# A change to a kernel

A Trainium2 kernel in raw Bass. Each change is traced through the code before it is run; then its result is given, and at the end why.

## The inputs

From the reference program:

~~~python
D_MODEL = 1024
BATCH = 1
SEQ = 512
DEPTH = 1
GRID_W = 64
CTX_LEN = 256
D_FF = 2816
MACARON_WEIGHT = 0.5
S5_WIDTH = 512
S5_GROUP = 16
S5_GROUPS = S5_WIDTH // S5_GROUP
S5_STATE = 64
GLA_HEADS = 4
GLA_DK = 64
GLA_DV = 128
GLA_KEY = GLA_HEADS * GLA_DK
GLA_VAL = GLA_HEADS * GLA_DV
GLA_GATE_RANK = 16
GLA_GATE_NORM = 16.0
GLA_CHUNK = 64
N_DIR = 2
N_BRANCH = 2
N_MOD = 9
RMS_EPS = 1e-6
D_IN = S5_WIDTH + 2 * GLA_KEY + 2 * GLA_VAL + N_DIR * GLA_GATE_RANK + N_BRANCH * D_MODEL
kernel_name = 'hybrid_s5_gla_macaron_dit_layer'
f32 = jnp.float32
~~~

The reference program's inputs, by name, type and shape:

~~~text
x: float32 [1, 512, 1024]
c: float32 [1, 1024]
ctx: float32 [1, 256, 1024]
c_ctx: float32 [1024]
ada_w: float32 [1, 1024, 9216]
ada_b: float32 [1, 9216]
ffn1_norm: float32 [1, 1024]
ffn1_w_gate: float32 [1, 1024, 2816]
ffn1_w_up: float32 [1, 1024, 2816]
ffn1_w_down: float32 [1, 2816, 1024]
mix_norm: float32 [1, 1024]
w_in: float32 [1, 1024, 4128]
s5_lambda_re: float32 [1, 2, 32, 64]
s5_lambda_im: float32 [1, 2, 32, 64]
s5_log_dt: float32 [1, 2, 32]
s5_b_re: float32 [1, 2, 32, 64, 16]
s5_b_im: float32 [1, 2, 32, 64, 16]
s5_c_re: float32 [1, 2, 32, 16, 64]
s5_c_im: float32 [1, 2, 32, 16, 64]
s5_d: float32 [1, 512]
s5_glu_w: float32 [1, 512, 512]
s5_glu_b: float32 [1, 512]
s5_out: float32 [1, 512, 1024]
gla_gate_up: float32 [1, 2, 16, 256]
gla_gate_b: float32 [1, 2, 256]
gla_norm: float32 [1, 512]
gla_out: float32 [1, 512, 1024]
w_o: float32 [1, 1024, 1024]
ffn2_norm: float32 [1, 1024]
ffn2_w_gate: float32 [1, 1024, 2816]
ffn2_w_up: float32 [1, 1024, 2816]
ffn2_w_down: float32 [1, 2816, 1024]
final_norm: float32 [1024]
~~~

## The kernel

This version passes the check below. Parts that the changes do not touch are left out, as marked.

~~~python
from contextlib import ExitStack
import math
import numpy as np
import concourse.bass as bass
from concourse import mybir
F32 = mybir.dt.float32
F32R = mybir.dt.float32r
I32 = mybir.dt.int32
ALU = mybir.AluOpType
ACT = mybir.ActivationFunctionType
AX = mybir.AxisListType
P = 128
D = 1024
KD = D // P
FF = 2816
NL, NC = 512, 256
NT = NL + NC
# ... lines 18 to 28 left out
RANK = 16
# ... lines 30 to 34 left out
SEG = 4
# ... lines 36 to 40 left out
class Seg:
    def __init__(self, jobs, tiles, side, late=False):
        self.jobs, self.step = jobs, 2 if side else 1
        self.down0 = 2 * tiles * self.step
        self.count = self.down0 + (2 * KD if late else KD)
    def gu(self, v):
        return self.jobs + v * self.step
    def side(self, v):
        return self.jobs + v * self.step + 1
    def down(self, k):
        return self.jobs + self.down0 + k
    def down_ctx(self, k):
        return self.jobs + self.down0 + KD + k
class Part:
    def __init__(self, reps, tiles, side, late, segs, units, jobs):
        self.reps, self.tiles, self.side, self.segs, self.units, self.jobs = reps, tiles, side, segs, units, jobs
        self.late = late
        self.useg = 2 * tiles + 4
        self.jseg = Seg(0, tiles, side, late).count
def _parts(spec):
    parts, segs, units, jobs = [], 0, 0, 0
    for reps, tiles, side, late in spec:
        p = Part(reps, tiles, side, late, segs, units, jobs)
        parts.append(p)
        segs, units, jobs = segs + reps, units + reps * p.useg, jobs + reps * p.jseg
# ... lines 66 to 83 left out
UNIT, JOB = {}, {}
# ... lines 85 to 105 left out
NADA = 9 * KD
# ... lines 107 to 124 left out
    for name, count, jobs in (("k", 2, JOB["k"]), ("q0", 1, JOB["q0"]), ("glr", 1, JOB["glr"]), ("q1", 1, JOB["q1"]), ("v", 4, JOB["v"]),
                              ("gb", 8, JOB["gb"]), ("ga", 8, JOB["ga"]), ("wo", 4, JOB["wo"])):
# ... lines 127 to 149 left out
def build(nc, a, out):
# ... lines 151 to 172 left out
    h_hi = place("h_hi", [P, KD, NT], F32R)
    h_lo = place("h_lo", [P, KD, NT], F32R)
# ... lines 175 to 179 left out
    mod = place("mod", [P, NADA, 2], F32)
    amul = place("amul", [P, 3, KD, 2], F32)
# ... lines 182 to 194 left out
    act_hi = place("act_hi", [P, SEG, NT], F32R)
    act_lo = place("act_lo", [P, SEG, NT], F32R)
    silu = place("silu", [P, 2, NT], F32)
    gu = place("gu", [P, 2, NT], F32)
# ... lines 199 to 222 left out
    glr = mix("glr", [2 * RANK, NT])
# ... lines 224 to 306 left out
    ps = nc.alloc_psum_tensor("ps", [P, 8, 512], F32)
    def lat(j):
        return ps[:, 2 * (j % 4), :]
    def ctx_(j):
        return ps[:, 2 * (j % 4) + 1, :]
# ... lines 312 to 315 left out
    def turned(c):
        return (lat, ctx_)[c % 2](MJ["yt", c // 2])
# ... lines 318 to 320 left out
        return lat(j)[:, c0:c0 + 2 * KD].rearrange("p (t v) -> p t v", v=2)
    def ada_vec(g, v):
        return ada_acc[:, v + ada_acc0(g), :]
    def ada_late(j):
# ... lines 325 to 330 stand in the diff
        return ctx_(JOB["ffn2"] + 3)[:, c]
    def rstd_half(h):
        return ctx_(JOB["ffn2"] + h)[:, 0:NL // 2]
    def ssq_lat():
        return ctx_(JOB["glr"])
    def ssq_ctx():
        return ctx_(JOB["glr"] + 1)[:, 0:NC]
    def rows_lat():
        return ctx_(JOB["q1"])[:, NC:NC + 4]
    def rows_ctx():
        return ctx_(JOB["q1"])[:, NC + 4:NC + 6]
    def rstd_lat():
        return ctx_(JOB["q0"])
    def rstd_ctx():
        return ctx_(JOB["q1"])[:, 0:NC]
    with ExitStack() as es:
        def sem(name):
            return es.enter_context(nc.semaphore(name))
        job_done = sem("job_done")
        slot_read = [sem(f"slot_read{s}") for s in range(4)]
        w_here = [sem(f"w_here{s}") for s in range(4)]
        w_split = sem("w_split")
# ... lines 353 to 372 left out
        act_hi_ok = sem("act_hi_ok")
        act_lo_ok = sem("act_lo_ok")
# ... lines 375 to 384 left out
        hb_hi_ok = sem("hb_hi_ok")
        hb_ok = sem("hb_ok")
# ... lines 387 to 393 left out
        xnc_ok = sem("xnc_ok")
        hc_hi_ok = sem("hc_hi_ok")
        hc_ok = sem("hc_ok")
# ... lines 397 to 402 stand in the diff
        slot_taken = sem("slot_taken")
        s5_act = sem("s5_act")
        s5_dve = sem("s5_dve")
# ... lines 406 to 446 left out
        block = es.enter_context(nc.Block())
        def wait_read(eng, j):
            if j >= 4:
                eng.wait_ge(slot_read[j % 4], j // 4)
        def was_read(eng, j):
            eng.wait_ge(slot_read[j % 4], j // 4 + 1)
        def is_done(eng, j):
            eng.wait_ge(job_done, j + 1)
# ... lines 455 to 462 left out
        def _(sp):
            def unit(n, src, view):
                s = n % 4 if isinstance(n, int) else None
                sp.wait_ge(w_split, n + 1)
# ... lines 467 to 496 left out
            def ffn(first, pre, parts, with_ada):
# ... lines 498 to 500 left out
                def seg(part, i):
                    tiles = part.tiles
                    u0 = first + part.units
# ... lines 504 to 507 left out
                    for v in range(2 * tiles):
# ... lines 509 to 511 left out
                        sp.wait_ge(w_split, n + (v + 1))
# ... lines 513 to 520 left out
                    for v in range(4):
# ... lines 522 to 525 left out
                        sp.wait_ge(w_split, n + (2 * tiles + v + 1))
# ... lines 527 to 559 left out
            sp.wait_ge(xn_ok, 2 * KD)
# ... lines 561 to 612 left out
            for t in range(4):
                for ready, c in ((out_low, slice(0, 512)), (out_high, slice(512, D))):
                    sp.wait_ge(ready, t + 1)
# ... lines 616 to 618 left out
        def _(pool):
            pool.sem_inc(w_split, 4)
# ... lines 621 to 627 left out
            def parts(s, cols, made):
                pool.tensor_scalar(w_hi[:, s, 0:cols], w_raw[:, s, 0:cols], 1.0, 1.0, ALU.mult, ALU.mult)\
                    .then_inc(hi_made, 1)
                pool.wait_ge(hi_made, made)
                pool.tensor_tensor(w_lo[:, s, 0:cols], w_raw[:, s, 0:cols], w_hi[:, s, 0:cols].bitcast(F32),
                                   ALU.subtract).then_inc(w_split, 1)
# ... lines 634 to 637 left out
            def ffn(units, jobs, parts_, fresh):
                def seg(part, i):
                    js = Seg(jobs + part.jobs, part.tiles, part.side)
                    for v in range(part.useg):
# ... lines 642 to 645 left out
                        else:
# ... lines 647 to 649 left out
                            pool.wait_ge(job_done, i * part.jseg + (user + 1))
# ... lines 651 to 657 left out
            while n < UNIT["ffn2"]:
                if n == UNIT["k"]:
                    pool.wait_ge(h_ok, KD + 3)
# ... lines 661 to 675 left out
        def _(pe):
            def split_mm(terms):
                last = None
                first = True
                for n, term in enumerate(terms):
# ... lines 681 to 688 left out
                    first = False
                return last
            def wv(s, k, c):
                return [w[:, s, 0:k * c].rearrange("p (k c) -> p k c", k=k) for w in (w_hi, w_lo)]
# ... lines 693 to 696 left out
            transpose(lat(JOB["vec"])[:, 0:P], vecs[:, :]).then_inc(job_done, 1)
            for k in range(KD):
# ... lines 699 to 704 left out
                last.then_inc(job_done, 1)
            def row_products(g):
# ... lines 707 to 713 left out
                last.then_inc(job_done, 1)
            def turn_row(g, count):
# ... lines 716 to 721 left out
                last.then_inc(job_done, count)
# ... lines 723 to 729 left out
            transpose(lat(j)[:, DG:2 * DG], lam_in[:, 1, :]).then_inc(job_done, 1)
# ... lines 731 to 736 left out
            last.then_inc(job_done, 1)
# ... lines 738 to 742 left out
            def s5_side(i, v, j):
# ... lines 744 to 761 left out
                last.then_inc(job_done, 1)
# ... lines 763 to 768 left out
            def ada_job(g, j):
                pe.wait_ge(acc_ok, ada_added(g, KD))
                wait_read(pe, j)
                ada_sums(ada_cols(j), g).then_inc(job_done, 1)
            def row_sums(j, n):
# ... lines 774 to 778 left out
                last.then_inc(job_done, 1)
            def norm_sum(j, n):
# ... lines 781 to 786 left out
                last.then_inc(job_done, 1)
# ... lines 788 to 793 left out
            def spread(o, tiles, made):
                pe.wait_ge(*made)
                for c, t in enumerate(tiles):
# ... lines 797 to 804 left out
            def half_spread(h):
                pe.wait_ge(rstd_half_ok[h], 1)
                for t in range(2):
                    last = pe.matmul(rstd_half(h)[:, P * t:P * t + P], root[:, 2 * h + t:2 * h + t + 1].to_broadcast([P, P]), ident[:, :],
                                     start=True, stop=True)
                last.then_inc(spread_half_ok[h], 1)
            def first_jobs(units, jobs):
                def part(v, k, c):
                    wh, wl = wv((units + v) % 4, KD, P)
                    for r, (st, h) in enumerate(((wl, h_hi), (wh, h_lo), (wh, h_hi))):
                        last = pe.matmul(lat(jobs + v)[:, c], st[:, k, :], h[:, k, c], start=(k == 0 and r == 0),
# ... lines 816 to 830 stand in the diff
                        half_spread(1)
                        pe.wait_ge(w_split, units + 7)
                        wait_read(pe, jobs + 2)
                    for k in range(KD):
                        part(2, k, c)
            def ffn(units, jobs, parts, n, norms, act_base):
                two = n == NT
                def seg(part, i):
                    tiles = part.tiles
                    u0 = units + part.units
                    un = i * part.useg + u0
                    js = Seg(jobs + part.jobs, tiles, part.side, part.late)
                    def slot_free(j):
                        pe.wait_ge(slot_read[j % 4], j // 4 + i * (part.jseg // 4))
                    joint = 2 if two and part.segs + i == 0 else 0
# ... lines 846 to 862 stand in the diff
                                first_jobs(un, js.jobs)
                            continue
                        s, j = (u0 + v) % 4, js.gu(v)
                        pe.wait_ge(w_split, un + (v + 5))
                        slot_free(j)
                        nth = part.segs + i
                        g = ada_summed(nth)
                        wh, wl = wv(s, KD, P)
                        terms = []
                        for k in range(KD):
                            if v == 0 and part.segs == 0:
                                terms.append((h_ok, KD * norms + k + 1))
                            if two:
                                mv = [(h_hi[:, k, 384 * q:384 * q + 384], h_lo[:, k, 384 * q:384 * q + 384],
                                       (lat, ctx_)[q](j)[:, 0:384]) for q in range(2)]
                            else:
                                mv = [(h_hi[:, k, 0:NL], h_lo[:, k, 0:NL], lat(j))]
                            terms.append((wh[:, k, :], wl[:, k, :], mv))
# ... lines 881 to 887 left out
                        last.then_inc(job_done, 1)
# ... lines 889 to 891 left out
                    def down_step(e, k):
                        v, q = e // 2, e % 2
                        j = js.down(e)
                        if k == 0:
                            if q == 0:
                                pe.wait_ge(w_split, un + (2 * tiles + v + 5))
                            slot_free(j)
                        wh, wl = wv((u0 + 2 * tiles + v) % 4, tiles, 256)
# ... lines 900 to 906 left out
                        if k == tiles - 1:
                            last.then_inc(job_done, 1)
                    def lat_step(e, k):
                        v, q = e // 2, e % 2
                        j = js.down(e)
                        if k == 0:
                            if q == 0:
                                pe.wait_ge(w_split, un + (2 * tiles + v + 5))
                            slot_free(j)
                        wh, wl = wv((u0 + 2 * tiles + v) % 4, tiles, 256)
                        c = slice(P * q, P * q + P)
                        for r, (st, mv) in enumerate(((wl, act_hi), (wh, act_lo), (wh, act_hi))):
                            last = pe.matmul(lat(j), st[:, k, c], mv[:, k, 0:NL], start=(k == 0 and r == 0),
                                             stop=(k == tiles - 1 and r == 2))
                        if k == tiles - 1:
                            last.then_inc(job_done, 1)
                    def ctx_step(e):
                        j = js.down_ctx(e)
                        slot_free(j)
                        wh, wl = wv((u0 + 2 * tiles + e // 2) % 4, tiles, 256)
                        c = slice(P * (e % 2), P * (e % 2) + P)
                        for k in range(tiles):
                            for r, (st, mv) in enumerate(((wl, act_hi), (wh, act_lo), (wh, act_hi))):
# ... lines 930 to 937 stand in the diff
                    for e in range(4, KD):
                        for k in range(tiles):
                            step(e, k)
                    if part.late:
# ... lines 942 to 945 left out
                        spread(rstd_lat(), range(4), (rstd_ok, 1))
# ... lines 947 to 953 left out
            def tall_terms(name, q, j, toks, c=P):
                n = UNIT[name] + q
                wh, wl = wv(n % 4, KD, c)
                terms = []
                for k in range(KD):
                    mv = [(h_hi[:, k, 0:NL], h_lo[:, k, 0:NL], lat(j)[0:c, :])]
                    if toks == NT:
                        mv.append((h_hi[:, k, NL:NT], h_lo[:, k, NL:NT], ctx_(j)[0:c, 0:NC]))
                    terms.append((wh[:, k, :], wl[:, k, :], mv))
                return terms
            def tall_job(name, q, j, toks, c=P):
                pe.wait_ge(w_split, UNIT[name] + q + 5)
                wait_read(pe, j)
                split_mm(tall_terms(name, q, j, toks, c)).then_inc(job_done, 1)
            def wide_job(name, j, cols, rows):
# ... lines 969 to 971 left out
                for k in range(KD):
                    s = (n + k // 2) % 4
                    if k % 2 == 0:
                        terms.append((w_split, n + k // 2 + 5))
                    mv = [(w_hi[:, s, 512 * (k % 2):512 * (k % 2) + 512], w_lo[:, s, 512 * (k % 2):512 * (k % 2) + 512],
# ... lines 977 to 982 stand in the diff
                    for r, (st, h) in enumerate(((wl, h_hi), (wh, h_lo), (wh, h_hi))):
                        last = pe.matmul(lat(j)[0:c, :], st[:, k, :], h[:, k, 0:NL], start=(k == 0 and r == 0),
                                         stop=(k == KD - 1 and r == 2))
                return last
            def contexts(name, q, j, c):
                wh, wl = wv((UNIT[name] + q) % 4, KD, c)
                for k in range(KD):
                    pe.wait_ge(hc_ok, k + 1)
                    for r, (st, h) in enumerate(((wl, h_hi), (wh, h_lo), (wh, h_hi))):
# ... lines 992 to 1006 stand in the diff
            latents("k", 0, JOB["k"], P, 0, KD)
            spread(rstd_ctx(), range(4, 6), (rstdc_ok, 1))
            pe.wait_ge(w_split, UNIT["k"] + 6)
            wait_read(pe, JOB["k"] + 1)
            latents("k", 1, JOB["k"] + 1, P, 0, KD)
            contexts("glr", 0, JOB["glr"], 2 * RANK)
            for q in range(2):
                contexts("k", q, JOB["k"] + q, P)
            def gate_logits(p):
# ... lines 1016 to 1018 left out
                for q in range(2):
                    last = pe.matmul((lat, ctx_)[q](j)[:, 0:384], gate_up[:, d, P * ti:P * ti + P],
                                     glr[:, 384 * q:384 * q + 384], start=True, stop=True)
                last.then_inc(job_done, 1)
            pe.wait_ge(small_in, 16 * (SMALL + 2))
            was_read(pe, JOB["glr"])
# ... lines 1025 to 1031 left out
            for t in range(6):
# ... lines 1033 to 1036 left out
                last.then_inc(job_done, 1)
            def turn_keys(p):
# ... lines 1039 to 1044 left out
                last.then_inc(job_done, 1)
            def scores(p):
# ... lines 1047 to 1053 left out
                last.then_inc(job_done, 1)
            def key_values(p):
# ... lines 1056 to 1058 left out
                for half in range(2):
# ... lines 1060 to 1070 left out
                    last.then_inc(job_done, 1)
            def readout(p):
                ti = p // 2
                pe.wait_ge(s_ok, p + 1)
                for t in range(4):
# ... lines 1076 to 1090 left out
                    last.then_inc(job_done, 1)
# ... lines 1092 to 1104 left out
            def turn_u(b, j):
# ... lines 1106 to 1112 left out
                last.then_inc(job_done, 1)
            def state_inputs(b, j):
# ... lines 1115 to 1125 left out
                last.then_inc(job_done, 1)
            def turn_o(c, j):
# ... lines 1128 to 1131 left out
                last.then_inc(job_done, 1)
# ... lines 1133 to 1145 left out
            def outputs(b):
# ... lines 1147 to 1157 left out
                last.then_inc(job_done, 1)
            def turn_y(p):
# ... lines 1160 to 1164 left out
                for c in (2 * p, 2 * p + 1):
                    for t in range(CH):
                        last = transpose(turned(c)[:, LCH * t:LCH * t + LCH], y_tok[:, t, P * c:P * c + P])
                    last.then_inc(*((turned_ok, 1) if c % 2 == 0 else (job_done, 1)))
            def out_product(name, i, j, yh, yl, ready=None):
                n = merge_unit(name, i)
                pe.wait_ge(w_split, n + 5)
                wait_read(pe, j)
                wh, wl = wv(n % 4, 4, 256)
# ... lines 1174 to 1179 left out
                split_mm(terms).then_inc(job_done, 1)
# ... lines 1181 to 1194 left out
            def out_job(q, j, c):
                n = UNIT["wo"] + q
                pe.wait_ge(w_split, n + 5)
                wait_read(pe, j)
                wh, wl = wv(n % 4, KD, P)
# ... lines 1200 to 1204 left out
                split_mm(terms).then_inc(job_done, 1)
# ... lines 1206 to 1221 left out
            for t in range(4):
# ... lines 1223 to 1228 left out
                last.then_inc(job_done, 1)
        @block.scalar
        def _(act):
            own = [0]
            def link(ins):
                own[0] += 1
                ins.then_inc(act_own, 1)
# ... lines 1236 to 1263 left out
            for v, row in enumerate((104, 112)):
                ins = act.activation(cs[:, :, v], vt[:, row:row + 8], ACT.Silu)
            ins.then_inc(silu_c, 1)
# ... lines 1267 to 1269 left out
            act.activation(root[:, :], root[:, :], ACT.Sqrt, bias=eps[:, :], scale=1.0 / D).then_inc(root_ok, 1)
# ... lines 1271 to 1279 left out
            def s5_trig():
# ... lines 1281 to 1284 left out
                act.activation(s5t[:, 11, :], s5t[:, 10, :], ACT.Sin, bias=halfpi[:, :], scale=-1.0).then_inc(s5_act, 1)
# ... lines 1286 to 1300 left out
            def norm(q, j, n):
# ... lines 1302 to 1316 left out
                for k in range(KD):
                    act.wait_ge(xn_ok, KD * q + k + 1)
                    act.activation(h_hi[:, k, 0:n], gu[:, k % 2, 0:n], ACT.Identity, bias=mod[:, 24 * q + k, 0:1])\
                        .then_inc(h_hi_ok, 1)
# ... lines 1321 to 1324 left out
            def ffn(jobs, parts, n, act_base):
                def seg(part, i):
                    js = Seg(jobs + part.jobs, part.tiles, part.side)
                    g = ADA_START + part.segs + i
                    for f in range(part.tiles):
# ... lines 1330 to 1333 left out
                        act.wait_ge(job_done, (jg + 1) + i * part.jseg)
# ... lines 1335 to 1338 left out
                        if part.side:
                            j = js.side(2 * f)
                            act.wait_ge(job_done, (j + 1) + i * part.jseg)
                            s5_side(i, f, j)
                            s5_out(i, f, (slot_read[j % 4], (j // 4 + 1) + i * (part.jseg // 4)))
                        dst, src = act_hi[:, f, 0:n], lat(ju)
                        if n == NT:
                            dst, src = dst.rearrange("p (b c) -> p b c", b=2), both(ju, 384)
                        act.wait_ge(gu_ok, i * SEG + (act_base + part.segs * SEG + f + 1))
                        act.activation(dst, src, ACT.Copy).then_inc(act_hi_ok, 1)
                        if n == NT and part.segs == 0 and f == 0:
# ... lines 1350 to 1357 left out
                    for i in range(part.reps):
                        seg(part, i)
            act.wait_ge(xn_ok, KD)
            act.wait_ge(shift_ok, 1)
# ... lines 1362 to 1367 stand in the diff
            act.activation(oms[:, 0:1], eps[:, :], ACT.Sqrt)
            for k in range(KD):
                was_read(act, JOB["norm1"] - 2 * KD + k)
                if k >= 2:
# ... lines 1372 to 1375 left out
            act.activation(root[:, 0:4], rows_lat(), ACT.Sqrt, bias=eps[:, :], scale=1.0 / D).then_inc(root_lat, 1)
# ... lines 1377 to 1380 left out
                act.activation(silu[:, k % 2, NL:NT], x[:, k, NL:NT], ACT.Square).then_inc(sqc_ok, 1)
            act.wait_ge(cols_ok, 2)
            ctx_square(0)
# ... lines 1384 to 1390 stand in the diff
            act.wait_ge(rows_done, 2)
            act.activation(root[:, 4:6], rows_ctx(), ACT.Sqrt, bias=eps[:, :], scale=1.0 / D).then_inc(root_ctx, 1)
            def w_major(t):
# ... lines 1394 to 1396 left out
            def evac_tokens(j, dst, n, rows, scale=1.0):
                is_done(act, j)
                ins = act.activation(w_major(dst[:, 0:NL]), row_major(lat(j)[0:rows, :]), ACT.Copy, scale=scale)
                if n == NT:
                    ins = act.activation(dst[:, NL:NT], ctx_(j)[0:rows, 0:NC], ACT.Copy)
                ins.then_inc(slot_read[j % 4], 1)
            for q in range(2):
                evac_tokens(JOB[f"q{q}"], qt[:, q, :], NL, P, DK ** -0.5)
            for k in range(KD):
                act.wait_ge(xnc_ok, k + 1)
                act.activation(h_hi[:, k, NL:NT], gu[:, k % 2, NL:NT], ACT.Identity, bias=mod[:, 24 + k, 1:2])\
# ... lines 1408 to 1410 left out
            for d in range(2):
                act.dma_start(gate_up[RANK * d:RANK * d + RANK, d, :], a["gla_gate_up"][0, d]).then_inc(small_in, 16)
# ... lines 1413 to 1415 left out
            def softplus(p):
# ... lines 1417 to 1420 left out
                link(act.activation(g[:, :].rearrange("p (b c) -> p b c", b=2), both(GJ["z", p], 384), ACT.Abs,
                                    bias=vt[:, 124 + 2 * (p % 2) + p // 2:125 + 2 * (p % 2) + p // 2]))
                link(act.activation(g[:, :], g[:, :], ACT.Exp, scale=-1.0))
                act.activation(g[:, :], g[:, :], ACT.Ln, bias=ones[:, 0:1]).then_inc(z_a, 1)
# ... lines 1425 to 1495 left out
            for name, b, j in CHUNK_JOBS:
# ... lines 1497 to 1499 left out
                if name == "ut":
                    act.activation(ut[:, 4 * b:4 * b + 4, :], lat(j)[:, 0:4 * NCH].rearrange("p (g c) -> p g c", g=4),
                                   ACT.Copy).then_inc(slot_read[j % 4], 1)
                    if b == 3:
                        act.wait_ge(o_rs, 1)
                        act.activation(oms[:, :], oms[:, :], ACT.Sqrt, bias=eps[:, :], scale=1.0 / DV).then_inc(o_rs, 1)
# ... lines 1506 to 1541 left out
            for c in range(4):
                j = MJ["glu", c]
                is_done(act, j)
                act.activation(lat(j), lat(j), ACT.Sigmoid, bias=vt[:, 120 + c:121 + c]).then_inc(glu_sig, 1)
# ... lines 1546 to 1551 left out
            def wo_square(k):
# ... lines 1553 to 1555 left out
                c = slice(0, NL) if k < 4 else HALF[0]
# ... lines 1557 to 1562 left out
            def root_half(h):
                act.wait_ge(rows_half_ok[h], 1)
                act.activation(root[:, 2 * h:2 * h + 2], rows_half(h), ACT.Sqrt, bias=eps[:, :], scale=1.0 / D)\
                    .then_inc(root_half_ok[h], 1)
# ... lines 1567 to 1573 stand in the diff
                wo_square(k)
            root_half(0)
            act.wait_ge(cols_ok, 3)
            wo_square_b(0)
            wo_square_b(1)
            for k in range(KD):
# ... lines 1580 to 1582 left out
                elif k == 4:
# ... lines 1584 to 1587 left out
            ffn(JOB["ffn2"], PARTS2, NL, FF // P)
            norm(3, JOB["norm3"], NL)
            act.wait_ge(rows_ok, 1)
            for t in range(4):
                j = JOB["out"] + t
                is_done(act, j)
                act.activation(out_sb[:, t, 0:512], ctx_(j), ACT.Copy, scale=root[:, t:t + 1]).then_inc(out_low, 1)
        @block.vector
        def _(dve):
            own = [0]
            def link(ins):
                own[0] += 1
                ins.then_inc(dve_own, 1)
                dve.wait_ge(dve_own, own[0])
            TT, TS, STT = dve.tensor_tensor, dve.tensor_scalar, dve.scalar_tensor_tensor
# ... lines 1603 to 1665 left out
            def s5_link(i, ins):
                s5_n[0] += 1
                ins.then_inc(s5_own, 1)
# ... lines 1669 to 1720 left out
            def ada_add(g, k):
# ... lines 1722 to 1724 left out
                for v in range(ada_vecs(g)):
# ... lines 1726 to 1728 left out
                    else:
                        dve.wait_ge(acc_ok, ada_added(g, k - 1) + v + 1)
                        STT(acc, tile, cs[:, k, v:v + 1], acc, ALU.mult, ALU.add).then_inc(acc_ok, 1)
# ... lines 1732 to 1753 left out
            def norm(q, n):
# ... lines 1755 to 1757 left out
                def xn(k):
                    if k >= 2:
                        dve.wait_ge(h_ok, KD * q + k - 1)
                    for c, v in parts:
                        ins = STT(gu[:, k % 2, c], x[:, k, c], amul[:, q, k, v:v + 1], rstd(j, c), ALU.mult, ALU.mult)
                    ins.then_inc(xn_ok, 1)
                    if k == KD - 1:
                        dve.wait_ge(xn_ok, KD * q + KD)
# ... lines 1766 to 1768 left out
                for k in range(KD):
                    if k + 1 < KD:
                        xn(k + 1)
                    dve.wait_ge(xn_ok, KD * q + k + 1)
                    dve.wait_ge(h_hi_ok, KD * q + k + 1)
                    for c, v in parts:
                        ins = STT(h_lo[:, k, c], gu[:, k % 2, c], mod[:, 24 * q + k, v:v + 1],
                                  h_hi[:, k, c].bitcast(F32), ALU.add, ALU.subtract)
                    ins.then_inc(h_ok, 1)
            def ffn(jobs, parts, n, q, act_base):
                def seg(part, i):
                    tiles = part.tiles
                    js = Seg(jobs + part.jobs, tiles, part.side, part.late)
                    a0 = act_base + part.segs * SEG
                    s5_n[0] = 0
                    def done(j):
                        dve.wait_ge(job_done, (j + 1) + i * part.jseg)
# ... lines 1786 to 1790 left out
                    for f_ in range(tiles):
# ... lines 1792 to 1810 left out
                        STT(up, up, 0.5, sl, ALU.mult, ALU.mult).then_inc(gu_ok, 1)
                        dve.wait_ge(gu_ok, i * SEG + (a0 + f_ + 1))
                        dve.wait_ge(act_hi_ok, i * SEG + (a0 + f_ + 1))
                        TT(lo, up, hi.bitcast(F32), ALU.subtract).then_inc(act_lo_ok, 1)
                        dve.wait_ge(act_lo_ok, i * SEG + (a0 + f_ + 1))
# ... lines 1816 to 1834 left out
                    for k in range(KD):
# ... lines 1836 to 1840 left out
                        ins = STT(x[:, k, 0:NL], lat(j), mod[:, g, 0:1], x[:, k, 0:NL], ALU.mult, ALU.add)
                        if n == NT:
                            ins = STT(x[:, k, NL:NT], ctx_(j)[:, 0:NC], mod[:, g, 1:2], x[:, k, NL:NT],
                                      ALU.mult, ALU.add)
                        ins.then_inc(slot_read[j % 4], 1)
# ... lines 1846 to 1859 left out
            def late_down(js):
                def token(k, c, v, j):
                    is_done(dve, j)
                    STT(x[:, k, c], lat(j)[:, 0:c.stop - c.start], mod[:, 16 + k, v:v + 1], x[:, k, c], ALU.mult, ALU.add)\
                        .then_inc(slot_read[j % 4], 1)
                scale_cols(1, 80)
                for k in range(KD):
                    token(k, slice(0, NL), 0, js.down(k))
# ... lines 1868 to 1870 left out
                for k in range(4):
                    token(k, slice(NL, NT), 1, js.down_ctx(k))
                dve.wait_ge(root_lat, 1)
                dve.reciprocal(root[:, 0:4], root[:, 0:4]).then_inc(rstd_ok, 1)
                token(4, slice(NL, NT), 1, js.down_ctx(4))
                dve.wait_ge(spread_done, 1)
                dve.wait_ge(cols_ok, 2)
                mixer_scaled(0)
# ... lines 1879 to 1886 stand in the diff
                    dve.tensor_copy(part, sq).then_inc(done, 1)
                else:
                    dve.wait_ge(done, k)
                    TT(part if k + 1 < KD else whole, part, sq, ALU.add).then_inc(done, 1)
            def lat_add(k):
                square_sum(k, ssq_lat(), ssq[:, 0:NL], silu[:, k % 2, 0:NL], sq_ok, ssq_ok)
            def ctx_add(k):
                square_sum(k, ssq_ctx(), ssq[:, NL:NT], silu[:, k % 2, NL:NT], sqc_ok, ssqc_ok)
# ... lines 1895 to 1908 stand in the diff
                    mixer_low(k)
                ctx_add(KD - 1)
                dve.wait_ge(root_ctx, 1)
                dve.reciprocal(root[:, 4:6], root[:, 4:6]).then_inc(rstdc_ok, 1)
                c = slice(NL, NT)
                dve.wait_ge(spread_done, 2)
                def xn_ctx(k):
                    if k >= 2:
                        dve.wait_ge(hc_ok, k - 1)
                    STT(gu[:, k % 2, c], x[:, k, c], amul[:, 1, k, 1:2], rstd_ctx(), ALU.mult, ALU.mult).then_inc(xnc_ok, 1)
                xn_ctx(0)
                for k in range(KD):
# ... lines 1921 to 1924 left out
                    STT(h_lo[:, k, c], gu[:, k % 2, c], mod[:, 24 + k, 1:2], h_hi[:, k, c].bitcast(F32),
                        ALU.add, ALU.subtract).then_inc(hc_ok, 1)
            def scaled_tile(k, j):
                for c, v in ((slice(0, NL), 0), (slice(NL, NT), 1)):
                    rs = lat(j) if v == 0 else ctx_(j)[:, 0:NC]
                    ins = STT(scaled[:, k, c], x[:, k, c], amul[:, 0, k, v:v + 1], rs, ALU.mult, ALU.mult)
                ins.then_inc(xn_ok, 1)
# ... lines 1932 to 1948 left out
            dve.wait_ge(xn_ok, KD)
# ... lines 1950 to 1952 left out
            dve.tensor_copy(ada_row[:, 0, 512:D], ctx_(j)[0:2, :]).then_inc(row_half_ok, 1)
# ... lines 1954 to 1956 left out
            j = JOB["col0"]
            is_done(dve, j)
            ada_bias(ada_cols(j), 0).then_inc(shift_ok, 1)
# ... lines 1960 to 1967 stand in the diff
            for k in range(5):
                ada_add(ADA_START, k)
            s5_angle()
# ... lines 1971 to 1996 left out
            def masked(p):
                d, j = p % 2, GJ["sc", p]
                is_done(dve, j)
                for hp in range(2):
                    ins = dve.copy_predicated(at_sb[:, d, hp, :, :],
                                              tri[:, d, :].unsqueeze(1).to_broadcast([P, 4, P]).bitcast(I32),
                                              (lat, ctx_)[hp](j).rearrange("p (t c) -> p t c", t=4))
                ins.then_inc(slot_read[j % 4], 1)
# ... lines 2005 to 2084 left out
            def advance(cur, prev, k, shape):
# ... lines 2086 to 2088 left out
                def part(c, r):
                    v = scan_part(c, shape)[r]
                    if len(shape) == 3:
                        v = v.rearrange("p (a b) g -> p a b g", a=shape[0])
                    return v
# ... lines 2094 to 2098 left out
                TT(part(1, slice(*low)), rows(prev, high), rows(c_im, high), ALU.mult).then_inc(scan_step, 1)
                TT(part(1, slice(*high)), rows(prev, low), rows(c_im, low), ALU.mult).then_inc(scan_step, 1)
# ... lines 2101 to 2206 left out
                dve.reciprocal(r, r).then_inc(rstd_half_ok[h], 1)
            def xn_half(h, k):
                c, made, low = HALF[h], (xn_ok, xnb_ok)[h], ((h_ok, 2 * KD), (hb_ok, 0))[h]
                if k == 0:
# ... lines 2211 to 2222 stand in the diff
                if k:
                    sum_a(k - 1)
                for e in ((0, 1), (2, 3), (4, 5), (6, 7), (), (), (), ())[k]:
                    ada_add(ADA_MIX, e)
# ... lines 2227 to 2283 left out
~~~

## The check

Each version is built for the chip and then run in the instruction-level simulator with its race detector on. The run must end, and the outputs must be finite and agree with the reference within bounds. A version can fail by a data race, a semaphore race, a deadlock, NaN or inf, wrong values, a read of memory that it has not written, or a refusal by the build. The simulator fills memory that was never written with NaN and refuses most reads of bytes that still belong to an earlier tile.

## Change 1, to the kernel above

~~~diff
--- before.py
+++ after.py
@@ -325,6 +325,10 @@
         return ctx_(j)[:, 0:2 * KD].rearrange("p (t v) -> p t v", v=2)
     ADA_COL = 384
     HALF = [slice(0, NL // 2), slice(NL // 2, NL)]
+    def scaled_half(h, k):
+        return ctx_(JOB["ffn2"] + k % 2)[:, NL // 2:NL]
+    def scaled_lat(k):
+        return gu[:, 1, 0:NL] if k % 2 else ctx_(JOB["glr"])
     def rows_half(h):
         return ctx_(JOB["ffn2"] + 2)[:, 2 * h:2 * h + 2]
     def ssq_half(c):
@@ -397,6 +401,7 @@
         xn_ok = sem("xn_ok")
         h_hi_ok = sem("h_hi_ok")
         h_ok = sem("h_ok")
+        h_first_ok = sem("h_first_ok")
         dve_own = sem("dve_own")
         act_own = sem("act_own")
         pool_own = sem("pool_own")
@@ -816,15 +821,31 @@
                                          stop=(k == KD - 1 and r == 2))
                     if k == KD - 1 and c is HALF[1]:
                         last.then_inc(job_done, 1)
+                def block(v, k, c, by_low, h, first=False, ends=False):
+                    st = wv((units + v) % 4, KD, P)[by_low]
+                    return pe.matmul(lat(jobs + v)[:, c], st[:, k, :], h[:, k, c], start=first, stop=ends)
                 for h, c in enumerate(HALF):
-                    ready = (h_ok, 2 * KD) if h == 0 else (hb_ok, 0)
-                    for k in range(KD):
-                        pe.wait_ge(ready[0], ready[1] + k + 1)
-                        for v in range(2):
-                            if k == 0 and h == 0:
-                                pe.wait_ge(w_split, units + v + 5)
-                                wait_read(pe, jobs + v)
-                            part(v, k, c)
+                    for k in range(KD + 1):
+                        if k < KD:
+                            if h == 0:
+                                pe.wait_ge(h_hi_ok, 2 * KD + k + 1)
+                            else:
+                                pe.wait_ge(hb_hi_ok, k + 1)
+                            for v in range(2):
+                                if k == 0 and h == 0:
+                                    pe.wait_ge(w_split, units + v + 5)
+                                    wait_read(pe, jobs + v)
+                                block(v, k, c, 1, h_hi, first=k == 0)
+                                block(v, k, c, 0, h_hi)
+                        if k:
+                            if h == 0:
+                                pe.wait_ge(h_ok, 2 * KD + k)
+                            else:
+                                pe.wait_ge(hb_ok, k)
+                            for v in range(2):
+                                last = block(v, k - 1, c, 0, h_lo, ends=k == KD)
+                                if k == KD and h == 1:
+                                    last.then_inc(job_done, 1)
                         if h == 0 and k == 6:
                             half_rows(1, (ssqb_ok, 4))
                     if h == 0:
@@ -846,17 +867,27 @@
                     for v in range(joint):
                         pe.wait_ge(w_split, un + (v + 5))
                         slot_free(js.gu(v))
-                    for k in range(KD if joint else 0):
-                        pe.wait_ge(h_ok, KD * norms + k + 1)
-                        for v in range(joint):
-                            wh, wl = wv((u0 + v) % 4, KD, P)
-                            for r, (st, h) in enumerate(((wl, h_hi), (wh, h_lo), (wh, h_hi))):
+                    def joint_block(v, k, q, by_low, h, first=False, ends=False):
+                        st = wv((u0 + v) % 4, KD, P)[by_low]
+                        return pe.matmul((lat, ctx_)[q](js.gu(v))[:, 0:384], st[:, k, :],
+                                         h[:, k, 384 * q:384 * q + 384], start=first, stop=ends)
+                    for k in range(KD + 1 if joint else 0):
+                        if k < KD:
+                            for q in range(2):
+                                if k == 0 and q == 0:
+                                    pe.wait_ge(h_first_ok, 1)
+                                elif k or q:
+                                    pe.wait_ge(h_hi_ok, k + 1)
+                                for v in range(joint):
+                                    joint_block(v, k, q, 1, h_hi, first=k == 0)
+                                    joint_block(v, k, q, 0, h_hi)
+                        if k:
+                            pe.wait_ge(h_ok, k)
+                            for v in range(joint):
                                 for q in range(2):
-                                    last = pe.matmul((lat, ctx_)[q](js.gu(v))[:, 0:384], st[:, k, :],
-                                                     h[:, k, 384 * q:384 * q + 384], start=(k == 0 and r == 0),
-                                                     stop=(k == KD - 1 and r == 2))
-                            if k == KD - 1:
-                                last.then_inc(job_done, 1)
+                                    last = joint_block(v, k - 1, q, 0, h_lo, ends=k == KD)
+                                if k == KD:
+                                    last.then_inc(job_done, 1)
                     for v in range(joint, 2 * tiles):
                         if not two and part.segs + i == 0 and v < 3:
                             if v == 0:
@@ -930,8 +961,23 @@
                                 last = pe.matmul(lat(j)[:, 0:NC], st[:, k, c], mv[:, k, NL:NT], start=(k == 0 and r == 0),
                                                  stop=(k == tiles - 1 and r == 2))
                         last.then_inc(job_done, 1)
+                    def lat_last(by_low, mv):
+                        k = tiles - 1
+                        for e in range(4):
+                            st = wv((u0 + 2 * tiles + e // 2) % 4, tiles, 256)[by_low]
+                            last = pe.matmul(lat(js.down(e)), st[:, k, P * (e % 2):P * (e % 2) + P], mv[:, k, 0:NL],
+                                             start=False, stop=mv is act_lo)
+                            if mv is act_lo:
+                                last.then_inc(job_done, 1)
                     step = lat_step if part.late else down_step
                     for k in range(tiles):
+                        if part.late and k == tiles - 1:
+                            pe.wait_ge(act_hi_ok, i * SEG + (act_base + part.segs * SEG + k + 1))
+                            lat_last(1, act_hi)
+                            lat_last(0, act_hi)
+                            pe.wait_ge(act_lo_ok, i * SEG + (act_base + part.segs * SEG + k + 1))
+                            lat_last(0, act_lo)
+                            continue
                         pe.wait_ge(act_lo_ok, i * SEG + (act_base + part.segs * SEG + k + 1))
                         for e in range(4):
                             step(e, k)
@@ -977,6 +1023,9 @@
                            lat(j)[0:rows, :])]
                     terms.append((cols(h_hi, k), cols(h_lo, k), mv))
                 split_mm(terms).then_inc(job_done, 1)
+            def latent(name, c, k, by_low, h, first=False, ends=False):
+                st = wv(UNIT[name] % 4, KD, c)[by_low]
+                return pe.matmul(lat(JOB[name])[0:c, :], st[:, k, :], h[:, k, 0:NL], start=first, stop=ends)
             def latents(name, q, j, c, k0, k1):
                 wh, wl = wv((UNIT[name] + q) % 4, KD, c)
                 for k in range(k0, k1):
@@ -992,15 +1041,22 @@
                         last = pe.matmul(ctx_(j)[0:c, 0:NC], st[:, k, :], h[:, k, NL:NT], start=(k == 0 and r == 0),
                                          stop=(k == KD - 1 and r == 2))
                 last.then_inc(job_done, 1)
-            for name in ("q0", "q1", "glr"):
-                pe.wait_ge(w_split, UNIT[name] + 5)
-                wait_read(pe, JOB[name])
-            for k in range(KD):
-                pe.wait_ge(h_ok, KD + k + 1)
-                for name in ("q0", "q1", "glr"):
-                    last = latents(name, 0, JOB[name], 2 * RANK if name == "glr" else P, k, k + 1)
-                    if k == KD - 1 and name != "glr":
-                        last.then_inc(job_done, 1)
+            firsts = (("q0", P), ("q1", P), ("glr", 2 * RANK))
+            for k in range(KD + 1):
+                if k < KD:
+                    pe.wait_ge(h_hi_ok, KD + k + 1)
+                    for name, c in firsts:
+                        if k == 0:
+                            pe.wait_ge(w_split, UNIT[name] + 5)
+                            wait_read(pe, JOB[name])
+                        latent(name, c, k, 1, h_hi, first=k == 0)
+                        latent(name, c, k, 0, h_hi)
+                if k:
+                    pe.wait_ge(h_ok, KD + k)
+                    for name, c in firsts:
+                        last = latent(name, c, k - 1, 0, h_lo, ends=k == KD)
+                        if k == KD and name != "glr":
+                            last.then_inc(job_done, 1)
             pe.wait_ge(w_split, UNIT["k"] + 5)
             wait_read(pe, JOB["k"])
             sum_rows(rows_ctx(), range(4, 6), (ssqc_ok, KD))
@@ -1362,6 +1418,8 @@
             for k in range(KD):
                 for c, v in ((slice(0, NL), 0), (slice(NL, NT), 1)):
                     ins = act.activation(h_hi[:, k, c], scaled[:, k, c], ACT.Identity, bias=mod[:, k, v:v + 1])
+                    if k == 0 and v == 0:
+                        ins.then_inc(h_first_ok, 1)
                 ins.then_inc(h_hi_ok, 1)
             act.activation(s5t[:, 1, :], s5t[:, 0, :], ACT.Exp).then_inc(s5_act, 1)
             ffn(JOB["ffn1"], PARTS1, NT, 0)
@@ -1384,7 +1442,7 @@
             ctx_square(1)
             for k in range(KD):
                 act.wait_ge(xn_ok, KD + k + 1)
-                act.activation(h_hi[:, k, 0:NL], gu[:, k % 2, 0:NL], ACT.Identity, bias=mod[:, 24 + k, 0:1])\
+                act.activation(h_hi[:, k, 0:NL], scaled_lat(k), ACT.Identity, bias=mod[:, 24 + k, 0:1])\
                     .then_inc(h_hi_ok, 1)
                 if 0 < k < KD - 1:
                     ctx_square(k + 1)
@@ -1567,7 +1625,7 @@
             def hi_half(h, k):
                 c = HALF[h]
                 act.wait_ge((xn_ok, xnb_ok)[h], (2 * KD, 0)[h] + k + 1)
-                act.activation(h_hi[:, k, c], gu[:, k % 2, c], ACT.Identity, bias=mod[:, 48 + k, 0:1])\
+                act.activation(h_hi[:, k, c], scaled_half(h, k), ACT.Identity, bias=mod[:, 48 + k, 0:1])\
                     .then_inc((h_hi_ok, hb_hi_ok)[h], 1)
             act.activation(oms[:, 0:1], eps[:, :], ACT.Sqrt)
             for k in range(KD):
@@ -1879,8 +1937,11 @@
                 mixer_scaled(1)
                 token(5, slice(NL, NT), 1, js.down_ctx(5))
                 mixer_low(0)
-                for k in range(6, KD):
-                    token(k, slice(NL, NT), 1, js.down_ctx(k))
+                token(6, slice(NL, NT), 1, js.down_ctx(6))
+                mixer_low(1)
+                mixer_scaled(2)
+                token(7, slice(NL, NT), 1, js.down_ctx(7))
+                ctx_add(0)
             def square_sum(k, part, whole, sq, made, done):
                 dve.wait_ge(made, k + 1)
                 if k == 0:
@@ -1895,14 +1956,14 @@
             def mixer_scaled(k):
                 if k >= 2:
                     dve.wait_ge(h_ok, KD + k - 1)
-                STT(gu[:, k % 2, 0:NL], x[:, k, 0:NL], amul[:, 1, k, 0:1], rstd_lat(), ALU.mult, ALU.mult).then_inc(xn_ok, 1)
+                STT(scaled_lat(k), x[:, k, 0:NL], amul[:, 1, k, 0:1], rstd_lat(), ALU.mult, ALU.mult).then_inc(xn_ok, 1)
             def mixer_low(k):
                 dve.wait_ge(xn_ok, KD + k + 1)
                 dve.wait_ge(h_hi_ok, KD + k + 1)
-                STT(h_lo[:, k, 0:NL], gu[:, k % 2, 0:NL], mod[:, 24 + k, 0:1], h_hi[:, k, 0:NL].bitcast(F32),
+                STT(h_lo[:, k, 0:NL], scaled_lat(k), mod[:, 24 + k, 0:1], h_hi[:, k, 0:NL].bitcast(F32),
                     ALU.add, ALU.subtract).then_inc(h_ok, 1)
             def norm_mixer():
-                for k in range(1, KD):
+                for k in range(2, KD):
                     if k + 1 < KD:
                         mixer_scaled(k + 1)
                     ctx_add(k - 1)
@@ -1960,8 +2021,11 @@
             dve.wait_ge(shift_ok, 1)
             dve.sem_inc(slot_read[j % 4], 1)
             for k in range(KD):
-                dve.wait_ge(h_hi_ok, k + 1)
+                if k == 0:
+                    dve.wait_ge(h_first_ok, 1)
                 for c, v in ((slice(0, NL), 0), (slice(NL, NT), 1)):
+                    if k or v:
+                        dve.wait_ge(h_hi_ok, k + 1)
                     ins = STT(h_lo[:, k, c], scaled[:, k, c], mod[:, k, v:v + 1], h_hi[:, k, c].bitcast(F32),
                               ALU.add, ALU.subtract)
                 ins.then_inc(h_ok, 1)
@@ -2211,12 +2275,14 @@
                     dve.wait_ge(spread_half_ok[h], 1)
                 if k >= 2:
                     dve.wait_ge(low[0], low[1] + k - 1)
-                STT(gu[:, k % 2, c], x[:, k, c], amul[:, 2, k, 0:1], rstd_half(h), ALU.mult, ALU.mult).then_inc(made, 1)
+                elif h:
+                    dve.wait_ge(h_ok, 3 * KD - 1 + k)
+                STT(scaled_half(h, k), x[:, k, c], amul[:, 2, k, 0:1], rstd_half(h), ALU.mult, ALU.mult).then_inc(made, 1)
             def low_half(h, k):
                 c, done = HALF[h], ((xn_ok, h_hi_ok, 2 * KD), (xnb_ok, hb_hi_ok, 0))[h]
                 dve.wait_ge(done[0], done[2] + k + 1)
                 dve.wait_ge(done[1], done[2] + k + 1)
-                STT(h_lo[:, k, c], gu[:, k % 2, c], mod[:, 48 + k, 0:1], h_hi[:, k, c].bitcast(F32),
+                STT(h_lo[:, k, c], scaled_half(h, k), mod[:, 48 + k, 0:1], h_hi[:, k, c].bitcast(F32),
                     ALU.add, ALU.subtract).then_inc((h_ok, hb_ok)[h], 1)
             for k in range(KD):
                 wo_add(k)
~~~

### Trace

1. The hunks in order.
 - Helpers: `scaled_half(h, k)` is columns 256:512 of the ctx bank of ffn2+k%2. `scaled_lat(k)` is `gu[:, 1]` for odd k and the ctx bank of glr for even k.
 - New semaphore `h_first_ok`.
 - PE `first_jobs`: products split, with high parts first and low parts one k later.
 - PE joint gate/up of ffn1: same split, with q blocks.
 - PE `lat_last` for the late part.
 - PE `latent` and the loop over q0, q1, glr.
 - ACT: `h_first_ok` increment, and reads through `scaled_lat` and `scaled_half`.
 - DVE: `late_down` order, `norm_mixer` from k=2, waits in the first `h_lo` loop, and a new wait in `xn_half`.

2. `h_first_ok`. ACT at k=0, v=0 writes `h_hi[:, 0, 0:512]` and increments `h_first_ok`. The v=1 instruction is another object and takes `h_hi_ok`. PE for k=0, q=0 reads columns 0:384, inside 0:512. For q=1 it reads 384:768 after `h_hi_ok` >= 1, which ACT raises in its strict FIFO after both halves. DVE for k=0 reads 0:512 after `h_first_ok`, then 512:768 after `h_hi_ok` 1. For k=1..7 both slices wait for k+1. Covered.

3. Joint sums. For v=0, k=0 the first matmul in `lat` carries `start`, and so does the first in `ctx_`, both with w_lo × h_hi. `wv` returns `(w_hi, w_lo)`, so index 1 is the low part. At k=1 the low term of k=0 comes after `h_ok` >= 1, and at k=8 the term of k=7 after `h_ok` >= 8. Each bank gets 24 products, the same three per k. `stop` is on the last one. Each `start` falls on its own 2 KiB bank, so no bits of another open group are cleared. `job_done` rises for v=0 and then v=1. The old wait had `KD * norms`. Is norms zero here? DVE's first loop is the first producer of `h_ok` shown and counts k+1 from zero, so the plain k fits.

4. `lat_last`. For k < tiles-1 the usual `lat_step` opens the four banks with `start` at k=0 and makes the `w_split` and slot waits. The last k runs w_lo×act_hi and w_hi×act_hi on `act_hi_ok`, then w_hi×act_lo on `act_lo_ok`. The counts use the same expression, and ACT increments `act_hi_ok` once per tile. `job_done` rises for e=0..3 in order. Would one tile leave a group unopened? The part table is left out. FF/P is 22 and SEG is 4, so a remainder of two or a full four is what fits, and neither skips k=0.

5. q0, q1, glr. PE waits `h_hi_ok` 9..16 and `h_ok` 9..16. ffn1 gave 8 of each. ACT's mixer loop gives `h_hi_ok`, and `mixer_low` gives `h_ok`. `wait_read` moved behind the `h_hi_ok` wait, but ACT's first high part needs only `xn_ok` from DVE after the spread, which PE issued before. At k=8 q0 and q1 increment, and glr is left to `contexts`. The banks `lat(q0)`, `lat(q1)`, `lat(glr)` are distinct.

6. `scaled_lat`. Even k lives in the ctx bank of glr, where `ssq_lat` was. `mixer_scaled(0)` follows `spread_done`, hence the finished sum. Reuse: `mixer_scaled(2)` waits `h_ok` 9, that is `mixer_low(0)`, which itself waited `h_hi_ok` 9, so ACT has read it. `mixer_scaled(3)` waits 10 for `gu[:, 1]`. The last, k=7, waits 14. PE next writes this bank in `contexts("glr", ...)` after `hc_ok` 1, which DVE produces after all mixer work. `rstd_lat` is in q0's ctx bank and `ssq_ctx` in the bank after glr, so neither shares with ACT's read. Each STT has at most one PSUM tensor input, `rstd_lat()` or `scaled_lat(k)`. The operands are legal, and the PSUM writes are 4-byte.

7. DVE order. `mixer_scaled` runs 0, 1, 2 and then 3..7. `mixer_low` runs 0, 1 and then 2..7. `ctx_add` runs 0, then 1..6, then 7. Nothing is lost or doubled. Can `mixer_low(1)` before token 7 hang? It needs ACT's high part 1. ACT does `ctx_square(0)`, `ctx_square(1)`, high 0, high 1, and only then `ctx_square(2)`. The old order already had `mixer_low(0)` before token 6, so those first squares do not need token 6 or 7. `ctx_square(2)` may wait for `ctx_add(0)`. Its body is left out.

8. `scaled_half` reuse. In h=0, k=2 waits `h_ok` 17, the low part of k=0. Both halves now share the same columns, unlike `gu[:, k % 2, c]`. For h=1 the new wait gives 23 at k=0 (low part 6 read, same slot) and 24 at k=1 (low part 7). For k>=2 it is `hb_ok` k-1. ACT's reads are covered because each low part waits for the high count.

9. PE against these banks. `half_spread(1)` writes the ctx bank of ffn2+1, columns 0:256, where odd tiles of h=0 live. PE reaches it after its k=8 trip with `h_ok` >= 24, when DVE and ACT have finished half 0. DVE's first tile of half 1 waits `spread_half_ok[1]`. `half_rows(1)` at k=6 writes the bank of ffn2+2, and sums are in ffn2+3. `lat` banks are separate.

10. ACT against DVE in one bank. During half 0, `xn_half(0, 1)` reads `rstd_half(0)`, columns 0:256 of ffn2's ctx bank, and writes the other bank. ACT may at that moment read `scaled_half(0, 0)`, columns 256:512 of the first bank. Nothing orders these two reads. The Trainium skill's PSUM page counts two readers from different engines in one bank and quadrant as a collision on the chip. Does a write ever meet an access of the other engine? `xn_half(0, 2)` writes the first bank while ACT is at most on k=1, in the second. In half 1 odd ACT reads again meet only reads of `rstd_half(1)`. So the only overlap is read with read on disjoint columns. No bytes conflict, and whether the detector reports such a pair is not settled by the printed lines.

11. `first_jobs` sums. For v=0, 1 each half opens with `start` at k=0. The second half's `start` clears bits over a bank whose first half is already complete, and data stays. `job_done` rises for v=0, v=1 at k=8, h=1, then for `part(2, ...)`. `hb_hi_ok` and `hb_ok` run 1..8 in the right places.

12. Weighing. Counts, flags and reuse waits agree everywhere printed. The riskiest new access is `scaled_half` shared by both halves, closed by `dve.wait_ge(h_ok, 3 * KD - 1 + k)` and, against PE, by the `h_ok` wait before `half_spread(1)`. The remaining doubt is the read-read bank overlap of step 10, a bank conflict if it is reported. The forecast is a pass.

Verdict before the run: it passes the check (chance of passing: 69 in 100).

### Result

The version failed with a data race.

~~~text
PsumBankConflict: PSUM bank conflict (core 0): DVE READ(ps) and the earlier Activation READ(ps) both use PSUM bank 5, partitions 0-31, and nothing orders them: the earlier instruction is Activation instruction #430 and engine DVE is only synchronized with Activation instructions through #429.
Prior Instruction I-10973 : ACT Activation wait:S[xn_ok]>=17 out=[dt.float32r@h_hi_52_set:[[6144, 128], [1, 256]]] in=[dt.float32@ps_set+2816:[[4096, 128], [1, 256]], dt.float32@mod_58_set+96:[[144, 128], [1, 1]], 1, 0] func=ActivationFunctionType.Identity  update:S[h_hi_ok]++1
Current Instruction I-12999 : DVE TensorScalarPtr out=[dt.float32@ps_set+3840:[[4096, 128], [1, 256]]] in=[dt.float32@x_54_set+768:[[6144, 128], [1, 256]], dt.float32@amul_59_set+34:[[48, 128], [1, 1]], dt.float32@ps_set+2560:[[4096, 128], [1, 256]]] op0=AluOpType.mult reverse0=False op1=AluOpType.mult reverse1=False apply_transpose=False is_tensor_scalar_addr=False is_scalar_tensor_tensor=True is_tensor_tensor_scan=False negate_second_output=False  update:S[xn_ok]++1
~~~

## Trying a fix

Step 10 named this pair: Activation #430 reads `scaled_half(0, 0)` at `ps_set+2816`, while DVE's `xn_half(0, 1)` reads `rstd_half(0)` at `ps_set+2560`, both bank 5. ACT's tiles must leave the bank of `rstd_half(h)`; half 1's odd tiles repeat the slip in bank 7.

~~~diff
--- before.py
+++ after.py
@@ -327,5 +327,5 @@
     HALF = [slice(0, NL // 2), slice(NL // 2, NL)]
     def scaled_half(h, k):
-        return ctx_(JOB["ffn2"] + k % 2)[:, NL // 2:NL]
+        return gu[:, 1, HALF[h]] if k % 2 else ctx_(JOB["ffn2"] + 1 - h)[:, NL // 2:NL]
     def scaled_lat(k):
         return gu[:, 1, 0:NL] if k % 2 else ctx_(JOB["glr"])
~~~

Even tiles now sit in the bank of the other half's `rstd_half`, odd tiles in `gu` as before the change. `half_spread(1)` follows `h_ok` 24, so bank 7 is quiet before it is written. Reuse at distance two keeps its waits, and the extra wait for half 1 is already met by then. The risk is a left-out access to bank 7 near the first tile, or a later fault that this one hid; a pass is likely. Chance of passing: 85 in 100.

The patched version passed the check.

The run confirms that separating ACT's tiles from the bank of `rstd_half(h)` cures the fault; the patched version was not run on a chip. It gives up the PSUM place for odd tiles, which return to `gu`. The wait `dve.wait_ge(h_ok, 3 * KD - 1 + k)` stays, though tiles of the two halves no longer share bytes and `spread_half_ok[1]` already follows `h_ok` 24; it could go. No run tested that, nor any other hunk alone.

## Why change 1 failed

The deciding rule is in the Trainium skill's PSUM page and in the message: two engines may not access one bank and quadrant at once, reads against reads included. In the kernel before the change ACT's `hi_half` read `gu[:, k % 2, c]`, not PSUM.

A run on a chip can go wrong where the two reads overlap in time: with streams made to overlap, the page measured ScalarE-read with VectorE-read raising the error on 20 of 20 executes, with mostly wrong data for colliding readers. This kernel on a chip: not run.

The trace in hindsight. Step 10 found the exact pair and then let it go: "No bytes conflict, and whether the detector reports such a pair is not settled by the printed lines." It was assumed that two reads of disjoint columns might be harmless to the check. The printed check does not name bank conflicts, but the PSUM page, which the step itself cites, includes reads against reads and disjoint columns, and the result shows that the detector reports such a pair. The forecast should have been a failure by a race.

The same step also dismissed half 1, where `xn_half(1, 2)` can read `rstd_half(1)` beside ACT's k=1 read, a second unordered pair likely to be reported. The patched version has neither. Step 12 then kept the overlap only as a remaining doubt, ranked it below an access that its waits close, and forecast a pass.

To carry over. When an SBUF scratch tile moves into PSUM, list every bank that each of TensorE, ScalarE and VectorE touches, inputs included, and require an ordering wherever two of these engines share a bank and quadrant, even for two reads of disjoint columns.
